# A change to a kernel

A Trainium2 kernel in raw Bass. Each change is traced through the code before it is run; then its result is given, and at the end why.

## The inputs

From the reference program:

~~~python
D_MODEL = 1024
BATCH = 1
SEQ = 512
DEPTH = 2
DEC_BATCH = 1
DEC_SEQ = 1024
PAST_LEN = 128
EPS = 1e-6
N_EVEN = (DEPTH + 1) // 2
N_ODD = DEPTH // 2
W_A = D_MODEL
S5_GROUP = 16
S5_GROUPS = W_A // S5_GROUP
S5_STATE = 64
MLA_HEADS = D_MODEL // 128
MLA_NOPE = 128
MLA_ROPE = 64
MLA_V = 128
W_B = MLA_HEADS * MLA_V
Q_LORA = (3 * D_MODEL) // 8
KV_LORA = D_MODEL // 4
ROPE_THETA = 10000.0
Q_BLOCK = 128
MLA_SCALE = (MLA_NOPE + MLA_ROPE) ** -0.5
W_C = D_MODEL
MLSTM_HEADS = 4
MLSTM_DH = W_C // MLSTM_HEADS
CONV_WIDTH = 3
CONV_PAD = CONV_WIDTH // 2
W_D = D_MODEL
GLA_HEADS = 4
GLA_DK_TOTAL = W_D // 2
GLA_DK = GLA_DK_TOTAL // GLA_HEADS
GLA_DV = W_D // GLA_HEADS
GATE_RANK = 16
GATE_TAU = 16.0
CHUNK = 64
EVEN_SPLITS = (W_A, W_A, Q_LORA, KV_LORA, MLA_ROPE, W_B)
IN_EVEN = sum(EVEN_SPLITS)
ODD_SPLITS = (W_C, W_C, W_C, W_C, 4 * MLSTM_HEADS, GLA_DK_TOTAL, GLA_DK_TOTAL, W_D, W_D, 2 * GATE_RANK)
IN_ODD = sum(ODD_SPLITS)
F32 = jnp.float32
~~~

The reference program's inputs, by name, type and shape:

~~~text
x_prompt: float32 [1, 512, 1024]
x_sample: float32 [1, 1024, 1024]
pre_norm: float32 [2, 1024]
post_norm: float32 [2, 1024]
e_w_in: float32 [1, 1024, 3776]
e_lam_re: float32 [1, 2, 64, 64]
e_lam_im: float32 [1, 2, 64, 64]
e_log_dt: float32 [1, 2, 64]
e_b_re: float32 [1, 2, 64, 64, 16]
e_b_im: float32 [1, 2, 64, 64, 16]
e_c_re: float32 [1, 2, 64, 16, 64]
e_c_im: float32 [1, 2, 64, 16, 64]
e_d_skip: float32 [1, 1024]
e_w_glu: float32 [1, 1024, 1024]
e_q_norm: float32 [1, 384]
e_w_uq: float32 [1, 384, 1536]
e_kv_norm: float32 [1, 256]
e_w_ukv: float32 [1, 256, 2048]
e_w_out: float32 [1, 2048, 1024]
o_w_in: float32 [1, 1024, 7216]
o_conv_w: float32 [1, 3, 1024]
o_conv_b: float32 [1, 1024]
o_w_q: float32 [1, 4, 256, 256]
o_w_k: float32 [1, 4, 256, 256]
o_gate_b: float32 [1, 16]
o_c_norm: float32 [1, 1024]
o_w_gate2: float32 [1, 2, 16, 512]
o_gate2_b: float32 [1, 2, 512]
o_d_norm: float32 [1, 1024]
o_w_out: float32 [1, 2048, 1024]
~~~

## The kernel

This version passes the check below. Parts that the changes do not touch are left out, as marked.

~~~python
from contextlib import ExitStack
import math
import numpy as np
import concourse.bass as bass
from concourse import mybir
F32 = mybir.dt.float32
F32R = mybir.dt.float32r
ALU = mybir.AluOpType
ACT = mybir.ActivationFunctionType
AX_X = mybir.AxisListType.X
AX_XY = mybir.AxisListType.XY
P = 128
D = 1024
KT = D // P
LP, LS = 512, 1024
T = LP + LS
# ... lines 17 to 24 left out
HEADS, NOPE, VD = 8, 128, 128
# ... lines 26 to 31 left out
MH, MD = 4, 256
# ... lines 33 to 38 left out
class Stage:
    def __init__(self, nc, tag):
        self.nc, self.tag, self.ctx, self.sems = nc, tag, ExitStack(), []
    def __enter__(self):
        return self
    def __exit__(self, *a):
        self.over()
    def over(self):
        for a, n in self.runs():
            self.nc.tensor.sem_clear(range(a, a + n))
        self.ctx.close()
    def runs(self):
        out = []
        for n in sorted(x.num for x in self.sems):
            if out and n == sum(out[-1]):
                out[-1][1] += 1
            else:
                out.append([n, 1])
        return out
    def sb(self, name, shape, dt=F32):
        return self.ctx.enter_context(self.nc.sbuf_tensor(f"{self.tag}_{name}", shape, dt))
    def ps(self, name, shape):
        return self.ctx.enter_context(self.nc.psum_tensor(f"{self.tag}_{name}", shape, F32))
    def sem(self, name):
        self.sems.append(self.ctx.enter_context(self.nc.semaphore(f"{self.tag}_{name}")))
        return self.sems[-1]
    def block(self):
        return self.nc.Block()
# ... lines 67 to 83 left out
            s.sb("ahead", [P, 35 * D + 64])
# ... lines 85 to 106 left out
class AttentionStart:
    KC = 5
    def __init__(self, nc, outer):
        with Stage(nc, "aw") as s:
            s.sb("ahead", [P, 35 * D + 64])
            self.cf = [s.sb(f"cf{u}", [P, self.KC, 512]) for u in range(2)]
            self.pos = s.sb("pos", [P, 2, LS])
            self.hraw = s.sb("hraw", [P, self.KC, P])
        self.first_in, self.second_in, self.pos_in, self.head_in = (
            outer.sem(x) for x in ("first_in", "second_in", "pos_in", "head_in"))
        self.y_out = [outer.sem(f"y_out{k}") for k in range(4)]
# ... lines 118 to 120 left out
def even_front(nc, d, after):
    NPAIR = G5 // 2
    Q = 2 * NPAIR
    TC = CH * GC
# ... lines 125 to 135 left out
    tiles += [("zb", E_ZB + k * P) for k in range(8)] + [("c", E_CQ + k * P) for k in range(5)]
    tiles += [("kr", E_CQ + QL + KVL)]
    NW = len(tiles)
    order = [(k, c) for c in range(3) for k in range(2)] + [(k, c) for k in range(2, NW) for c in range(3)]
    NG = len(order)
# ... lines 141 to 151 left out
    with Stage(nc, "ef") as s:
        hhi = s.sb("hhi", [P, KT, T], F32R)
        hlo = s.sb("hlo", [P, KT, T], F32R)
# ... lines 155 to 173 left out
        rows = s.sb("rows", [2 * GC, 2, 15, GC])
# ... lines 175 to 196 left out
        ring = [s.ps(f"ring{k}", [P, 512]) for k in range(3)]
# ... lines 198 to 202 left out
        after.bank = pb
        const_in, s5_in, warm_set, warm_done = (s.sem(x) for x in ("const_in", "s5_in", "warm_set", "warm_done"))
        x_in = [s.sem(f"x_in{u}") for u in range(4)]
        sq_done, ms_done, rt_done, rs_done, xn_done, tp_done, hf_done, hi_done, lo_done = (
# ... lines 207 to 221 left out
        with s.block() as block:
# ... lines 223 to 354 left out
            def _(act):
# ... lines 356 to 392 left out
                def block_diag(b):
# ... lines 394 to 396 left out
                    for h in range(2):
                        r = slice(64 * h, 64 * h + 64)
                        for x, sign in enumerate((1.0, -1.0)):
                            one = bp[r, x, 0, 0, TC - GC:TC]
                            both = bass.AP(one.tensor, one.offset, [one.ap[0], (TC + GC, 2), (TC, 2), (1, GC)])
# ... lines 402 to 499 left out
            def _(dve):
# ... lines 501 to 514 left out
                def gains(i):
                    dve.wait_ge(tp_done, i + 1)
                    if i >= 2:
                        dve.wait_ge(lo_done, i - 1)
# ... lines 519 to 690 left out
                def lag_rows(b):
# ... lines 692 to 700 left out
                    tt(rows[:, :, 7, :], mid[:, :, :], k4[:, :, 2 * TC - GC:2 * TC], ALU.add).then_inc(row_done, 1)
# ... lines 702 to 734 left out
            def _(pe):
# ... lines 736 to 742 left out
                def group(n):
                    k, c = order[n]
                    pe.wait_ge(wlo_done, k + 1)
                    pe.wait_ge(lo_done, 4 * (c + 1))
# ... lines 747 to 854 left out
def glu(nc, d, start, after):
    NW, NG, KC = D // W256, 6, 5
    TG = NW * NG
    chunk, F0 = start.CHUNK, start.F0
    order = [(0, h, c) for c in chunk for h in range(2)] + [(t, h, c) for t in range(1, NW) for h in range(2) for c in chunk]
    NORM, SQUARE = (8, 12, 18), (3, 7, 13)
    with Stage(nc, "gl") as s:
# ... lines 862 to 871 left out
        s.sb("gap", [P, 424])
# ... lines 873 to 875 left out
        ring = [s.ps(f"ring{k}", [P, 512]) for k in range(4)]
# ... lines 877 to 886 left out
        gs_done, y_done = s.sem("gs_done"), s.sem("y_done")
        y_out = after.y_out
# ... lines 889 to 894 left out
        def made(t, h):
            return KT + 2 * (t - 1) + h + 1 if t else KT
        with s.block() as block:
            @block.sync
            def _(sp):
# ... lines 900 to 902 left out
                def latents(i):
                    if i >= 2:
                        sp.wait_ge(cf_out[i % 2], 16)
                    sp.dma_start(cf[i % 2][:, :, :], d["q2"][0:KC * P, cut(chunk[i])].rearrange("(k p) t -> p k t", p=P)).then_inc(cf_in[i % 2], 16)
                def gated_in(g):
                    _, _, c = order[g]
                    rows, cols = place(g)
                    if g >= 4:
                        sp.wait_ge(y_out[g % 4], 16 * (g // 4))
                    sp.dma_start(gt[g % 4][:, :].rearrange("p (t n) -> p t n", t=4 if c else 8), branch(rows.start // P, c)).then_inc(gz_in[g % 4], 16)
                    sp.dma_start(za[g % 4][:, :], d["za"][rows, cols]).then_inc(gz_in[g % 4], 16)
# ... lines 914 to 926 left out
                for g in range(4, TG):
                    gated_in(g)
                    if g % NG == 0 and 2 <= g // NG + 1 < NW:
                        t = g // NG + 1
                        sp.wait_ge(w_ready, made(t - 2, 1))
                        weights(t)
                    if g - 5 in NORM:
                        i = NORM.index(g - 5)
                        sp.wait_ge(cn_done, KC * (i + 1))
                        sp.dma_start(d["q2"][0:KC * P, cut(chunk[i])].rearrange("(k p) t -> p k t", p=P), cf[i % 2][:, :, :]).then_inc(cf_out[i % 2], 16)
                        if i == 0:
                            latents(2)
                    if g == TG - 2:
                        sp.wait_ge(grp_done, 3 * NG)
                        sp.wait_ge(w_ready, made(2, 1))
                        for u, done in enumerate((after.first_in, after.second_in)):
                            sp.wait_ge(cf_out[u], 16)
                            sp.dma_start(after.cf[u][:, :, :], d["q2"][0:KC * P, cut(chunk[u])].rearrange("(k p) t -> p k t", p=P)).then_inc(done, 16)
                        for x in range(2):
                            sp.dma_start(after.pos[:, x, :], d["rope_fm"][x][:, LP:T]).then_inc(after.pos_in, 16)
                        sp.dma_start(after.hraw[:, 0:3, :], d["w_uq_nope"][:, 0:P].rearrange("(k p) n -> p k n", p=P)).then_inc(after.head_in, 16)
                        sp.dma_start(after.hraw[:, 3:5, :], d["e_w_ukv"][:, 0:P].rearrange("(k p) n -> p k n", p=P)).then_inc(after.head_in, 16)
# ... lines 949 to 951 left out
            def _(pool):
                def w_low(t):
                    u = t % 2
                    for h in range(2):
                        n = slice(h * P, (h + 1) * P)
                        pool.wait_ge(whi_done, made(t, h))
# ... lines 958 to 969 left out
            def _(act):
                def w_high(t):
                    u = t % 2
                    act.wait_ge(w_in[u], 16 * KT * ((t + 1) // 2))
                    if t >= 2:
                        act.wait_ge(grp_done, NG * (t - 1))
                        act.wait_ge(w_ready, made(t - 2, 1))
# ... lines 977 to 979 left out
                def high(i):
# ... lines 981 to 992 left out
                def gate(g):
# ... lines 994 to 996 left out
                    act.activation(sg[g % 2][:, :], start.bank[g] if g < 2 else ring[g % 4][:, :], ACT.Sigmoid).then_inc(sg_done, 1)
                for i in range(KT, 2 * KT):
                    high(i)
                for g in range(2):
                    gate(g)
                for i in range(2 * KT, 3 * KT):
                    high(i)
                w_high(1)
                for g in range(TG):
                    if g >= 2:
                        gate(g)
                    if g:
                        rows, cols = place(g - 1)
                        act.wait_ge(y_done, g)
                        act.dma_start(d["yt"][rows, cols], gt[(g - 1) % 4][:, :]).then_inc(y_out[(g - 1) % 4], 16)
# ... lines 1012 to 1017 left out
                rows, cols = place(TG - 1)
                act.wait_ge(y_done, TG)
                act.dma_start(d["yt"][rows, cols], gt[(TG - 1) % 4][:, :]).then_inc(y_out[(TG - 1) % 4], 16)
                after.stored(act, (0, 1))
            @block.vector
            def _(dve):
                def low(i):
                    j, k = divmod(i, KT)
# ... lines 1026 to 1033 left out
                def scaled(i):
# ... lines 1035 to 1039 left out
                    for k in range(KC):
# ... lines 1041 to 1044 left out
                for g in range(TG):
# ... lines 1046 to 1049 left out
                    dve.tensor_tensor(gt[g % 4][:, :], gt[g % 4][:, :], za[g % 4][:, :], ALU.mult).then_inc(y_done, 1)
# ... lines 1051 to 1055 left out
            def _(pe):
                def squares(i):
# ... lines 1058 to 1060 left out
                    if i >= 2:
                        pe.wait_ge(cn_done, KC * (i - 1))
# ... lines 1063 to 1071 left out
                for j in range(1, 3):
                    gh, gl = ghi[chunk[j]], glo[chunk[j]]
                    for f in range(KT):
                        pe.wait_ge(glo_done, j * KT + f + 1)
                        for h in range(2):
                            out, wc = ring[(2 * j + h) % 4][:, :], slice(h * P, (h + 1) * P)
# ... lines 1078 to 1082 left out
                for g in range(NG, TG):
# ... lines 1084 to 1087 left out
                    pe.wait_ge(w_ready, made(t, h))
                    pe.wait_ge(sg_done, g - 3)
                    wc = slice(h * P, (h + 1) * P)
                    for f in range(KT):
                        pe.matmul(ring[g % 4][:, :], whi[u][:, f, wc], ghi[c][:, f, :], start=(f == 0), stop=False)
                        pe.matmul(ring[g % 4][:, :], whi[u][:, f, wc], glo[c][:, f, :], start=False, stop=False)
                        mm = pe.matmul(ring[g % 4][:, :], wlo[u][:, f, wc], ghi[c][:, f, :], start=False,
                                       stop=(f == KT - 1))
                    mm.then_inc(grp_done, 1)
# ... lines 1097 to 1104 stand in the diff
        return 2 if n % 12 < 8 else 1
    def before(n):
        return n // 12 * 20 + sum(parts(x) for x in range(n % 12))
    def fillers(n):
        h, r = divmod(n, 12)
# ... lines 1110 to 1112 left out
        elif r == 2:
            out = [("q", h, 0)]
        elif r == 3:
            out = [("k", h, 0)]
        elif r == 5 and h % 2 == 0:
            out = [("v", h // 2, b) for b in range(2)]
        elif r == 8 and h + 1 < HEADS:
            out = [("k", h + 1, 1), ("k", h + 1, 2)]
        elif r in (9, 10) and h + 1 < HEADS:
# ... lines 1122 to 1130 left out
    for n in range(STEPS + 6):
        if 2 <= n < STEPS + 2:
            ring_items += [("t", n - 2, g) for g in range(parts(n - 2))]
        if n < STEPS:
            ring_items += fillers(n)
            proj += fillers(n)
    slot = {x: i for i, x in enumerate(ring_items)}
    made = {x: i + 1 for i, x in enumerate(proj)}
# ... lines 1139 to 1154 stand in the diff
            kr2 = o_.sb("kr2", [P, 2, T])
            rope = o_.sb("rope", [P, 2, LS])
            r1 = [o_.sb(f"r1{u}", [P, 512]) for u in range(2)]
            o_.sb("r2", [P, 2 * 512])
# ... lines 1159 to 1167 stand in the diff
        r2 = [o[:, :], sc[1][:, 512:1024]]
        const_in, third_in, rope_set, over = (s.sem(x) for x in ("const_in", "third_in", "rope_set", "over"))
        kr_in, kr_mul, kr_done, kr_hi, kr_split = (s.sem(x) for x in ("kr_in", "kr_mul", "kr_done", "kr_hi", "kr_split"))
        chi_done, clo_done = s.sem("chi_done"), s.sem("clo_done")
        hw_in, hhi_done, hlo_done, vw_in, vhi_done, vlo_done, rhi_done, rlo_done = (
            s.sem(x) for x in ("hw_in", "hhi_done", "hlo_done", "vw_in", "vhi_done", "vlo_done", "rhi_done", "rlo_done"))
        rw_in = [s.sem(f"rw_in{u}") for u in range(2)]
        pj_mm, ph_done, pl_done, rope_mm, sign_set, swap_done, rope_mul, rope_done = (
            s.sem(x) for x in ("pj_mm", "ph_done", "pl_done", "rope_mm", "sign_set", "swap_done", "rope_mul", "rope_done"))
        rope_out = [s.sem(f"rope_out{u}") for u in range(2)]
        qr_in, qr_hi, qr_done = s.sem("qr_in"), s.sem("qr_hi"), s.sem("qr_done")
        sc_done, mx_done, nm_done, exp_done, rs_done, pr_done, tr_done, hi_done, lo_done, o_done, y_done = (
            s.sem(x) for x in ("sc_done", "mx_done", "nm_done", "exp_done", "rs_done", "pr_done", "tr_done", "hi_done",
                               "lo_done", "o_done", "y_done"))
        z_in = [s.sem(f"z_in{u}") for u in range(3)]
        y_out = [s.sem(f"y_out{u}") for u in range(3)]
# ... lines 1184 to 1196 left out
            kind, h, c = x
            if kind == "v":
                return (vh if hi else vl)[:, 2 * c:2 * c + 2, :, :].rearrange("p n j v -> p (n j v)")
            return {"q": (qnl, qnh), "k": (knl, knh)}[kind][hi][:, cut(c)]
# ... lines 1201 to 1221 stand in the diff
                def rope_weights(p):
                    if p >= 2:
                        sp.wait_ge(rhi_done, p - 1)
                        sp.wait_ge(rlo_done, p - 1)
# ... lines 1226 to 1233 left out
                def query_rope(h):
                    if h:
                        sp.wait_ge(qr_hi, 2 * h)
                        sp.wait_ge(qr_done, 2 * h)
                    for x in range(2):
                        at = h // 2 * P + 64 * x + 32 * (h % 2)
# ... lines 1240 to 1256 stand in the diff
                start.stored(sp, (2, 3))
                sp.dma_start(ident[:, :], d["ident"][:, :]).then_inc(const_in, 16)
                sp.wait_ge(clo_done, 2)
                sp.dma_start(cf[0][:, :, :], d["q2"][0:KC * P, cut(chunk[2])].rearrange("(k p) t -> p k t", p=P)).then_inc(third_in, 16)
                sp.wait_ge(rope_set, 2)
                sp.wait_ge(hlo_done, 1)
                for a in range(2):
                    sp.dma_start(kr2[64 * a:64 * a + 64, :, :], d["q2"][KC * P:(KC + 1) * P, :].rearrange("(x p) t -> p x t", x=2)).then_inc(kr_in, 16)
                rope_weights(2)
                for p in range(4):
                    for c in chunk:
                        rope_store(p, c)
                    if p == 0:
                        for u in range(2):
                            sp.wait_ge(rope_out[u], 16 * (2 - u))
# ... lines 1272 to 1297 stand in the diff
                    pool.wait_ge(hhi_done, h + 1)
                    if h:
                        pool.wait_ge(pj_mm, made["k", h - 1, 0])
                    pool.tensor_tensor(hlo[:, :, :], (hraw if h else start.hraw)[:, :, :], hhi[:, :, :].bitcast(F32), ALU.subtract).then_inc(hlo_done, 1)
                def value_low(p):
                    pool.wait_ge(vhi_done, p + 1)
                    if p:
                        pool.wait_ge(pj_mm, made["v", p - 1, 1])
                    pool.tensor_tensor(wlv[:, :, :, :], vraw[:, :, :, :], whv[:, :, :, :].bitcast(F32), ALU.subtract).then_inc(vlo_done, 1)
# ... lines 1307 to 1318 left out
                def query_split(h, long):
                    t = slice(LP, T) if long else slice(0, LP)
# ... lines 1321 to 1337 left out
                for n in range(STEPS):
                    h, r = divmod(n, 12)
                    if r == 0:
                        query_split(h, False)
                    if r == 6 and h + 1 < HEADS:
                        head_low(h + 1)
                    if r == 7 and h % 2 == 1 and h + 1 < HEADS:
                        value_low((h + 1) // 2)
                    if r == 8 and h + 1 < HEADS:
                        query_split(h + 1, True)
            @block.scalar
            def _(act):
# ... lines 1350 to 1355 left out
                def head_high(h):
                    if h:
                        act.wait_ge(hw_in, 32 * h)
                        act.wait_ge(pj_mm, made["k", h - 1, 0])
                    else:
                        act.wait_ge(start.head_in, 32)
                    act.activation(hhi[:, :, :], (hraw if h else start.hraw)[:, :, :], ACT.Copy).then_inc(hhi_done, 1)
                def value_high(p):
                    act.wait_ge(vw_in, 32 * (p + 1))
                    if p:
                        act.wait_ge(pj_mm, made["v", p - 1, 1])
                    act.activation(whv[:, :, :, :], vraw[:, :, :, :], ACT.Copy).then_inc(vhi_done, 1)
# ... lines 1368 to 1372 left out
                def rope_swap(x):
# ... lines 1374 to 1377 left out
                    for a in range(2):
                        of, to = slice(64 * (1 - a), 64 * (2 - a)), slice(64 * a, 64 * (a + 1))
                        act.activation(r2[i % 2][to, :], ring[slot[x] % 3][of, :], ACT.Copy, scale=sign[of, :]).then_inc(swap_done, 1)
                def project_high(x):
                    act.wait_ge(pj_mm, made[x])
                    act.wait_ge(*reader(x))
                    act.activation(target(x, True), ring[slot[x] % 3][:, :], ACT.Copy).then_inc(ph_done, 1)
                def exponent(n):
                    u, ln = n % 3, tile_of(n)[2][1]
                    act.wait_ge(nm_done, n + 1)
                    if n >= 3:
                        act.wait_ge(tr_done, before(n - 2))
                    act.activation(pr[u][:, 0:ln], sc[n % 2][:, 0:ln], ACT.Exp, bias=st[u][:, 1:2],
                                   scale=MLA_SCALE, accum_out=st[u][:, 2:3]).then_inc(exp_done, 1)
                def scaled(n):
                    u, ln = n % 3, tile_of(n)[2][1]
                    act.wait_ge(rs_done, n + 1)
                    act.activation(pr[u][:, 0:ln], pr[u][:, 0:ln], ACT.Copy, scale=st[u][:, 3:4]).then_inc(pr_done, 1)
# ... lines 1396 to 1404 stand in the diff
                first_high(1, slice(0, 3))
                rope_high(0)
                latent_high(1)
                start.stored(act, (2, 3))
# ... lines 1409 to 1427 left out
                for n in range(STEPS + 2):
                    h, r = divmod(n, 12)
# ... lines 1430 to 1435 left out
                    if 1 <= n < STEPS + 1:
# ... lines 1437 to 1439 left out
                    if n < STEPS:
# ... lines 1441 to 1443 left out
                        if r == 5 and h + 1 < HEADS:
                            head_high(h + 1)
                        if r == 6 and h % 2 == 1 and h + 1 < HEADS:
                            value_high((h + 1) // 2)
                    if n == STEPS - 2:
                        ahead.high(act, 0)
            @block.vector
            def _(dve):
# ... lines 1452 to 1468 left out
                def query_rope(x):
# ... lines 1470 to 1477 left out
                    tt(by_position(r1[u][:, :], c), by_position(ring[slot[x] % 3][:, :], c), table(0, c), ALU.mult).then_inc(rope_mul, 1)
# ... lines 1479 to 1481 left out
                def project_low(x):
                    dve.wait_ge(ph_done, made[x])
                    dve.wait_ge(*reader(x))
                    tt(target(x, False), ring[slot[x] % 3][:, :], target(x, True).bitcast(F32), ALU.subtract).then_inc(pl_done, 1)
                def peak(n):
                    b, ln = st[n % 3], tile_of(n)[2][1]
# ... lines 1488 to 1490 left out
                    dve.tensor_reduce(b[:, 0:1], sc[n % 2][:, 0:ln], AX_X, ALU.max).then_inc(mx_done, 1)
                    dve.wait_ge(mx_done, n + 1)
                    dve.tensor_scalar(b[:, 1:2], b[:, 0:1], -MLA_SCALE, None, ALU.mult).then_inc(nm_done, 1)
                def inverse(n):
                    b = st[n % 3]
                    dve.wait_ge(exp_done, n + 1)
                    dve.reciprocal(b[:, 3:4], b[:, 2:3]).then_inc(rs_done, 1)
# ... lines 1498 to 1511 stand in the diff
                start.stored(dve, (2, 3))
                dve.memset(sign, 1.0).then_inc(sign_set, 1)
                dve.wait_ge(sign_set, 1)
                for a in (0, 96):
# ... lines 1516 to 1532 left out
                for n in range(STEPS + 6):
                    if n == 2:
                        for u in range(2):
                            dve.wait_ge(rope_out[u], 96)
                    if 1 <= n < STEPS + 1:
                        inverse(n - 1)
                    if 2 <= n < STEPS + 2:
# ... lines 1540 to 1549 stand in the diff
                    if n == STEPS - 2:
                        ahead.low(dve, 0)
            @block.tensor
            def _(pe):
                def free(x):
                    i = slot[x]
# ... lines 1556 to 1558 left out
                    if was[0] == "t":
                        pe.wait_ge(lo_done, before(was[1]) + was[2] + 1)
                    elif was[0] == "r":
                        pe.wait_ge(rope_mul, 2 * roped[was] + 1)
                    else:
                        pe.wait_ge(pl_done, made[was])
# ... lines 1565 to 1570 left out
                def project(x):
                    kind, h, c = x
                    free(x)
                    out = ring[slot[x] % 3]
                    if kind == "v":
                        pe.wait_ge(vlo_done, h + 1)
                        pe.wait_ge(clo_done, {2: 1, 3: 1, 4: 3, 5: 3}.get(c, 4))
                        for b in range(2):
                            t = slice((2 * c + b) * P, (2 * c + b + 1) * P)
                            mm = sums(out[:, b * 256:(b + 1) * 256].rearrange("p (j v) -> p j v", j=2),
                                      [((chi[:, 3 + k, t], clo[:, 3 + k, t]), (whv[:, k, :, :], wlv[:, k, :, :])) for k in range(2)])
                    else:
                        pe.wait_ge(hlo_done, h + 1)
                        pe.wait_ge(clo_done, 1 if kind == "k" and c == chunk[0] else chunk.index(c) + 2)
                        ks = range(3) if kind == "q" else range(3, KC)
                        mm = sums(out[:, :], [((hhi[:, k, :], hlo[:, k, :]), (chi[:, k, cut(c)], clo[:, k, cut(c)])) for k in ks])
                    mm.then_inc(pj_mm, 1)
                def rope_group(x):
# ... lines 1589 to 1592 left out
                    sums(ring[slot[x] % 3][:, :],
                         [((rhi[p % 2][:, k, :], rlo[p % 2][:, k, :]), (chi[:, k, cut(c)], clo[:, k, cut(c)])) for k in range(3)]).then_inc(rope_mm, 1)
                def scores(n, c):
                    h, t, (t0, ln) = tile_of(n)
                    r = n % 12
                    q = slice(t * P, (t + 1) * P)
                    if c == 0:
                        if r == 0:
                            pe.wait_ge(pl_done, made["q", h, 1] if h else made["q", 0, 2])
                            pe.wait_ge(qr_done, 2 * h + 1)
                            pe.wait_ge(kr_split, 3)
                        elif r == 4:
                            pe.wait_ge(pl_done, made["q", h, 2])
                        elif r == 8:
                            pe.wait_ge(pl_done, made["k", h, 0])
# ... lines 1608 to 1610 left out
                    elif n == 1:
                        pe.wait_ge(rope_done, 12)
                    out, k = sc[n % 2][:, cut(c)], slice(t0 + c * 512, t0 + (c + 1) * 512)
# ... lines 1614 to 1620 left out
                def turn(n, g):
                    if g == 0:
                        pe.wait_ge(pr_done, n + 1)
                    free(("t", n, g))
                    for c in range(4):
# ... lines 1626 to 1644 stand in the diff
                for x in opening:
                    (rope_group if x[0] == "r" else project)(x)
                pe.wait_ge(const_in, 16)
                for n in range(STEPS + 6):
                    for g in range(2):
                        if n < STEPS and g < parts(n):
# ... lines 1651 to 1658 stand in the diff
class FirstPass:
    NT1 = 3
    KO = 2 * D // P
    def __init__(self, nc, outer, tag, w_out, yt, even):
        self.w = w_out.rearrange("(k p) n -> p k n", p=P)
        self.wg = w_out.rearrange("(k g c) n -> k c g n", g=8, c=GC)
        self.yt = yt.rearrange("(k p) t -> p k t", p=P)
        self.even = even
        self.order = list(range(self.KO)) if even else [(k + KT) % self.KO for k in range(self.KO)]
        with Stage(nc, tag) as s:
# ... lines 1669 to 1673 left out
            if not even:
                s.sb("gap", [P, 4 * D])
# ... lines 1676 to 1681 left out
        self.bytes = 4 * (2 * D + 2 * 3 * self.KO * P + 3 * D)
# ... lines 1683 to 1686 left out
        self.loaded, self.made = (2, 1) if even else (5, 2)
        if not even:
            self.y_out = [outer.sem(f"y_out{u}") for u in range(4)]
    def piece(self, i):
        return self.xt[i // 2 % 2][:, i % 2 * 512:i % 2 * 512 + self.NT1 * P].rearrange("p (u t) -> p u t", u=self.NT1)
    def load(self, sp, i):
# ... lines 1693 to 1698 left out
        sp.dma_start(self.piece(i), self.yt[:, k, 0:self.NT1 * P].rearrange("p (u t) -> p u t", u=self.NT1)).then_inc(self.p_in[i % 4], 16)
    def high(self, act, i):
# ... lines 1701 to 1721 left out
class OddStart:
    NT0 = 4
    def __init__(self, outer):
# ... lines 1725 to 1727 left out
        (self.sq_done, self.ms_done, self.rt_done, self.rs_done, self.xn_done, self.tp_done, self.hf_done, self.hi_done,
         self.lo_done) = (outer.sem(x) for x in ("sq_done", "ms_done", "rt_done", "rs_done", "xn_done", "tp_done", "hf_done",
                                                 "hi_done", "lo_done"))
# ... lines 1731 to 1733 left out
class CellStart:
    G0 = 5
    CHUNK = (1, 2, 0)
    def __init__(self, nc, outer):
        with Stage(nc, "mw") as s:
            s.sb("q", [P, 6 * D])
            self.mb = s.sb("mb0", [P, 2, LS])
# ... lines 1741 to 1744 left out
            self.a = s.sb("a", [P, 2, T])
            self.cs = s.sb("cs", [P, MH, 2, NT, 2])
            self.mask = s.sb("mask", [P, 2, P])
            s.sb("gap", [P, 64])
            self.ahi, self.alo = (s.sb(x, [P, 2, T], F32R) for x in ("ahi", "alo"))
# ... lines 1750 to 1754 left out
    def part(self, g):
        i, m = divmod(g, 2)
        c = self.CHUNK[i]
        return i, slice(m * P, (m + 1) * P), slice(c * 512, (c + 1) * 512)
    def matrix(self, pe, out):
        for k in range(2):
            rows, cols = slice(k * P, (k + 1) * P), slice(k * MD, (k + 1) * MD)
# ... lines 1762 to 1767 left out
        _, wc, tc = self.part(g)
# ... lines 1769 to 1773 left out
def out_projection(nc, d, tag, pre, post, segments, even, odd=None):
    KO, NT1, order = pre.KO, pre.NT1, pre.order
    LAST = 4
    segs, first = [], 0
    for x, out, t0, n in segments:
# ... lines 1779 to 1782 left out
        s.sb("ahead", [P, pre.bytes // 4])
        w1raw = s.sb("w1raw", [P, 4, 2, 512])
    with Stage(nc, tag) as s:
        s.sb("ahead", [P, pre.bytes // 4 - 3 * D])
# ... lines 1787 to 1818 left out
        yt = d["yt"].rearrange("(k p) t -> p k t", p=P)
        if odd:
            hc_in, half_done, w1_in = s.sem("hc_in"), s.sem("half_done"), s.sem("w1_in")
            hhi, hlo = (x[:, 0:2, :, :].rearrange("p u (a k) t -> p (u a) k t", a=2) for x in (yhi, ylo))
            hraw = [raw[1][:, :].rearrange("p (k n) -> p k n", k=KT), w1raw[:, 2:4, 0, :].rearrange("p a (k n) -> p a k n", n=P)]
# ... lines 1824 to 1838 left out
        with s.block() as block:
            @block.sync
            def _(sp):
                def tile(m):
                    for b in range(2):
# ... lines 1844 to 1848 left out
                        sp.dma_start(raw[j % 3][:, :].rearrange("p (k t) -> p k t", k=KO // 2),
                                     yt[:, order[b * KT]:order[b * KT] + KT, m * P:(m + 1) * P]).then_inc(raw_in[j % 3], 16)
# ... lines 1851 to 1856 left out
                for i in range(pre.loaded, KO):
                    if not even and i == KT:
                        for u in range(4):
                            sp.wait_ge(pre.y_out[u], 16 * NT * MH // 4)
# ... lines 1861 to 1867 left out
                def h_load(i):
# ... lines 1869 to 1871 left out
                    if i >= 2:
                        sp.wait_ge(odd.lo_done, i - 1)
# ... lines 1874 to 1876 left out
                for m in range(2, total):
# ... lines 1878 to 1883 left out
                    if odd and m == total - 1:
                        h_load(1)
                        sp.wait_ge(ylo_done, 2 * (total - NT1) - 2)
                        sp.dma_start(hraw[0], d["gate_w"].rearrange("(k p) n -> p k n", p=P)).then_inc(odd.w_in, 16)
                    residual(m)
                if odd:
# ... lines 1890 to 1896 left out
                    for k in (2, 3):
                        sp.wait_ge(odd.lo_done, 6 - k)
# ... lines 1899 to 1901 left out
            def _(pool):
# ... lines 1903 to 1913 left out
                for i in range(OddStart.NT0 if odd else 0):
                    pool.wait_ge(odd.hi_done, i + 1)
                    pool.tensor_tensor(hlo[:, i, :, :], hx[i % 2][:, :].rearrange("p (k t) -> p k t", k=KT),
                                       hhi[:, i, :, :].bitcast(F32), ALU.subtract).then_inc(odd.lo_done, 1)
            @block.scalar
            def _(act):
# ... lines 1920 to 1926 left out
                def h_hi(i):
                    act.wait_ge(odd.hf_done, 2 * (i + 1))
                    act.wait_ge(mm_done, total - 2 + i // 2)
                    act.activation(hhi[:, i, :, :], hx[i % 2][:, :].rearrange("p (k t) -> p k t", k=KT), ACT.Copy).then_inc(odd.hi_done, 1)
                def w_hi(k):
# ... lines 1932 to 1937 left out
                    act.activation(hwhi[k], hraw[k], ACT.Copy).then_inc(odd.whi_done, 1)
# ... lines 1939 to 1967 left out
            def _(dve):
# ... lines 1969 to 1984 left out
                def w_lo(k):
                    dve.wait_ge(odd.whi_done, k + 1)
                    dve.tensor_tensor(hwlo[k], hraw[k], hwhi[k].bitcast(F32), ALU.subtract).then_inc(odd.wlo_done, 1)
# ... lines 1988 to 2017 left out
            def _(pe):
# ... lines 2019 to 2028 left out
                def first_group():
                    pe.wait_ge(odd.wlo_done, 1)
                    pe.wait_ge(odd.lo_done, OddStart.NT0)
# ... lines 2032 to 2072 left out
def odd_front(nc, d, start, cell):
# ... lines 2074 to 2080 left out
    NW = len(tiles)
    OUT_AT = (6, 8, 9, 11, 13)
    NT0 = OddStart.NT0
    order = [(k, c) for c in range(3) for k in range(4)] + [(k, c) for k in range(4, NW) for c in range(3)]
    NG = len(order)
# ... lines 2086 to 2088 left out
    def before(k):
        return k - 4 if k < 6 else k - 2
# ... lines 2091 to 2110 left out
    def slot(n):
# ... lines 2112 to 2127 left out
        s.sb("ahead", [P, 28 * D + 512])
        w23 = s.sb("w23", [P, 4, KT, P], F32R)
    with Stage(nc, "of") as s:
# ... lines 2131 to 2144 left out
        s.sb("gap", [P, 32 + 192])
# ... lines 2146 to 2148 left out
        sb_ = s.sb("sb", [P, NT, GV])
# ... lines 2150 to 2162 left out
        hhi, hlo = (start.h0[0], h1hi, h2hi), (start.h0[1], h1lo, h2lo)
        (w0hi, w1hi), (w0lo, w1lo) = start.w01
        stage, ahead = start.stage, start.raw23
# ... lines 2166 to 2183 left out
        ring = [s.ps(f"ring{k}", [P, 512]) for k in range(3)]
# ... lines 2185 to 2194 left out
        xn_done, tp_done, hf_done, hi_done, lo_done = start.xn_done, start.tp_done, start.hf_done, start.hi_done, start.lo_done
# ... lines 2196 to 2204 left out
        a_mm, am_mul, am_done, o_mm, osq_done, oms_done, ort_done, ors_done, y_done, y_mm, yo_done = (
            s.sem(n) for n in ("a_mm", "am_mul", "am_done", "o_mm", "osq_done", "oms_done", "ort_done", "ors_done", "y_done", "y_mm", "yo_done"))
        z_in = [s.sem(f"z_in{u}") for u in range(2)]
        y_out = [s.sem(f"y_out{u}") for u in range(2)]
# ... lines 2209 to 2215 left out
        with s.block() as block:
            @block.sync
            def _(sp):
# ... lines 2219 to 2249 left out
                def head_load(h):
# ... lines 2251 to 2254 left out
                    else:
                        sp.wait_ge(lo_done, NT)
# ... lines 2257 to 2262 left out
                def z_load(h, n):
                    g = h * NT + n
                    if n == 0:
                        for a in range(2):
                            wait_tile("zd", 2 * h + a)
                    if g >= 2:
                        sp.wait_ge(yo_done, 2 * (g - 1))
                    sp.dma_start(zg[g % 2][:, :, :], d["kn"][h * GV:(h + 1) * GV, n * P:(n + 1) * P].rearrange("(a p) t -> p a t", p=P)).then_inc(z_in[g % 2], 16)
                def y_store(h, n):
                    g = h * NT + n
                    sp.wait_ge(yo_done, 2 * (g + 1))
                    sp.dma_start(d["yt"][D + h * GV:D + (h + 1) * GV, n * P:(n + 1) * P].rearrange("(a p) t -> p a t", p=P),
                                 yo[g % 2][:, :, :]).then_inc(y_out[g % 2], 16)
# ... lines 2276 to 2301 left out
                def cell_load():
# ... lines 2303 to 2311 left out
                    for x in range(2):
                        sp.dma_start(cell.mb[:, x, :], d["mrow"][MH * (1 - x), LP:T].partition_broadcast(P)).then_inc(cell.mb_in, 16)
# ... lines 2314 to 2582 left out
            def _(dve):
# ... lines 2584 to 2660 left out
                def root_mean(h, n):
                    g = h * NT + n
                    w_ = st[g % 2]
# ... lines 2664 to 2946 left out
def mlstm(nc, d, ahead, start):
    NC, CW_ = LS // W256, W256
    SEGS = [(LP + CW_ * j, 2) for j in range(NC)] + [(0, LP // P)]
    NH = sum(nb for _, nb in SEGS)
    NS_ = 2 * NC
# ... lines 2952 to 2987 left out
    slot = {x: i for i, x in enumerate(ring_items)}
    with Stage(nc, "mh") as s:
# ... lines 2990 to 2995 left out
        s.sb("gap", [P, 3 * D - 32])
        oz = [s.sb(f"oz{u}", [P, 2, 2, P]) for u in range(4)]
        yt = [s.sb(f"yt{u}", [P, 2, P]) for u in range(4)]
# ... lines 2999 to 3014 left out
        ring = [s.ps(f"ring{u}", [P, 512]) for u in range(4)]
# ... lines 3016 to 3024 left out
        y_out = ahead.y_out
# ... lines 3026 to 3030 left out
        sq_done, ms_done, rt_done, rs_done, y_done, t_mm, oz_done, yt_done = (
# ... lines 3032 to 3046 left out
        with s.block() as block:
# ... lines 3048 to 3186 left out
            def _(act):
                def high(h, i):
# ... lines 3189 to 3217 left out
                def exps(k):
# ... lines 3219 to 3221 left out
                    x, t0 = (0, seg * CW_) if b < NS_ else (1, 0)
# ... lines 3223 to 3341 left out
            def _(dve):
# ... lines 3343 to 3347 left out
                def faded(h, g):
# ... lines 3349 to 3352 left out
                    t0 = 512 * i
# ... lines 3354 to 3364 left out
                def weighted(h, i):
                    dve.wait_ge(s_mm, 8 * h + i + 1)
                    src = at_ring("s", h, i)
                    for b in ((2 * i, 2 * i + 1) if i < NC else (NC + i,)):
                        seg, j = blocks[b]
                        mid, w, t0 = (j + 1) * P, width(seg), j * CW_ if b < NS_ else 0
# ... lines 3371 to 3414 left out
                def gated(g):
                    h = g // NH
                    if g == 0:
                        dve.wait_ge(gain_in, 16)
                    dve.wait_ge(t_mm, g + 1)
                    dve.wait_ge(oz_done, g + 1)
                    if g >= 4:
                        dve.wait_ge(y_out[g % 4], 16 * (g // 4))
                    for x in range(2):
                        dve.scalar_tensor_tensor(yt[g % 4][:, x, :], at_ring("t", g)[:, x * P:(x + 1) * P], gain[:, 2 * h + x:2 * h + x + 1],
                                                 gates(g, 0)[:, x, :], ALU.mult, ALU.mult).then_inc(yt_done, 1)
# ... lines 3426 to 3486 left out
            def _(pe):
# ... lines 3488 to 3522 left out
                def scores(h, i):
# ... lines 3524 to 3528 left out
                    for b in ((2 * i, 2 * i + 1) if i < NC else (NC + i,)):
                        seg, j = blocks[b]
                        t0, w = SEGS[seg][0], width(seg)
# ... lines 3532 to 3653 left out
def even_layer(nc, d):
# ... lines 3655 to 3660 left out
    ahead = FirstPass(nc, sems["ex"], "ew", d["e_w_out"], d["yt"], True)
# ... lines 3662 to 3669 left out
    ahead = FirstPass(nc, sems["oy"], "ow", d["o_w_out"], d["yt"], False)
# ... lines 3671 to 3673 left out
def odd_layer(nc, d):
    last, ahead = d["linked"]
# ... lines 3676 to 3763 left out
~~~

## The check

Each version is built for the chip and then run in the instruction-level simulator with its race detector on. The run must end, and the outputs must be finite and agree with the reference within bounds. A version can fail by a data race, a semaphore race, a deadlock, NaN or inf, wrong values, a read of memory that it has not written, or a refusal by the build. The simulator fills memory that was never written with NaN and refuses most reads of bytes that still belong to an earlier tile.

## Change 1, to the kernel above

~~~diff
--- before.py
+++ after.py
@@ -1097,8 +1097,9 @@
 def attention(nc, d, ahead, start):
     KC = 5
     STEPS = 12 * HEADS
+    QUADS = STEPS // 4
     chunk = (1, 2, 0)
-    local = [4 + r if r < 8 else r - 8 for r in range(12)]
+    local = [4, 5, 6, 7, 10, 11, 8, 9, 0, 1, 2, 3]
     def tile_of(n):
         return n // 12, local[n % 12], (LP, LS) if n % 12 < 8 else (0, LP)
     def parts(n):
@@ -1139,16 +1140,19 @@
     roped = {x: i for i, x in enumerate([x for x in opening if x[0] == "r"])}
     with Stage(nc, "at") as s:
         chi, clo = s.sb("chi", [P, KC, T], F32R), s.sb("clo", [P, KC, T], F32R)
-        vraw = s.sb("vraw", [P, 2, 2, VD])
+        with Stage(nc, "ar") as w_:
+            vraw = w_.sb("vraw", [P, 2, 2, VD])
+            w_.sb("high", [P, KC, P])
+            hraw = w_.sb("hraw", [P, KC, P])
+        wlv = s.sb("wlv", [P, 2, 2, VD], F32R)
         hhi, hlo = (s.sb(x, [P, KC, P], F32R) for x in ("hhi", "hlo"))
-        whv, wlv = (s.sb(x, [P, 2, 2, VD], F32R) for x in ("whv", "wlv"))
-        assert ahead.bytes <= 4 * (2 * KC * T + 2 * KC * P + 3 * 4 * VD)
+        whv = s.sb("whv", [P, 2, 2, VD], F32R)
+        assert ahead.bytes <= 4 * (2 * KC * T + 2 * KC * P + 2 * 4 * VD)
         ident = s.sb("ident", [P, P])
         st = [s.sb(f"st{u}", [P, 4]) for u in range(3)]
         qnh, qnl, qr, knh, knl, krh, krl = (s.sb(x, [P, T], F32R) for x in ("qnh", "qnl", "qr", "knh", "knl", "krh", "krl"))
         vh, vl = (s.sb(x, [P, NT, 2, VD], F32R) for x in ("vh", "vl"))
-        hraw = s.sb("hraw", [P, KC, P])
-        s.sb("gap", [P, 40])
+        zb = [s.sb(f"zb{u}", [P, 512]) for u in range(3)]
         cf, pos, pos_in = start.cf, start.pos, start.pos_in
         with Stage(nc, "ap") as o_:
             o_.sb("latents", [P, 2, KC, 512])
@@ -1159,9 +1163,8 @@
             rraw = [o_.sb(f"rraw{u}", [P, 3, P]) for u in range(2)]
             rhi, rlo = ([o_.sb(f"{x}{u}", [P, 3, P], F32R) for u in range(2)] for x in ("rhi", "rlo"))
         qrr = s.sb("qrr", [P, T])
-        zb, y = ([s.sb(f"{x}{u}", [P, 256]) for u in range(3)] for x in ("zb", "y"))
         pr = [s.sb(f"pr{u}", [P, LS]) for u in range(3)]
-        pth, ptl = ([s.sb(f"{x}{u}", [P, LS // P, 2, P], F32R) for u in range(2)] for x in ("pth", "ptl"))
+        pth, ptl = (s.sb(x, [P, 3, LS // P, 2, P], F32R) for x in ("pth", "ptl"))
         sc = [s.ps(f"sc{u}", [P, LS]) for u in range(2)]
         ring = [s.ps(f"ring{u}", [P, 512]) for u in range(3)]
         o = s.ps("o", [P, 512])
@@ -1201,21 +1204,18 @@
         def reader(x):
             kind, h, c = x
             if kind == "v":
-                return o_done, 12 * h - 6 + (4 if c >= 2 else 6) if h else 0
+                return o_done, 6 * h - 3 + (2 if c >= 2 else 3) if h else 0
             return sc_done, 12 * h - 12 + (8 if c else 12) if h else 0
         with s.block() as block:
             @block.sync
             def _(sp):
                 def head_weights(h):
-                    if h > 1:
-                        sp.wait_ge(hhi_done, h)
-                        sp.wait_ge(hlo_done, h)
+                    sp.wait_ge(pj_mm, made["k", h - 1, 0])
                     sp.dma_start(hraw[:, 0:3, :], wn[:, :, h * P:(h + 1) * P]).then_inc(hw_in, 16)
                     sp.dma_start(hraw[:, 3:5, :], wkv[:, :, 2 * h * P:(2 * h + 1) * P]).then_inc(hw_in, 16)
                 def value_weights(p):
                     if p:
-                        sp.wait_ge(vhi_done, p)
-                        sp.wait_ge(vlo_done, p)
+                        sp.wait_ge(pj_mm, made["v", p - 1, 1])
                     for j in range(2):
                         at = (2 * (2 * p + j) + 1) * P
                         sp.dma_start(vraw[:, :, j, :], wkv[:, :, at:at + P]).then_inc(vw_in, 16)
@@ -1240,17 +1240,18 @@
                         for a in range(2):
                             sp.dma_start(qrr[64 * a + 32 * x:64 * a + 32 * x + 32, :], d["qr"][at:at + 32, :]).then_inc(qr_in, 16)
                 def place(m):
-                    h, t, _ = tile_of(2 * m)
-                    return slice(h * P, (h + 1) * P), slice(t * P, (t + 2) * P)
+                    h, k = divmod(m, 3)
+                    t = (4, 8, 0)[k]
+                    return slice(h * P, (h + 1) * P), slice(t * P, (t + 4) * P)
                 def z_load(m):
                     rows, t = place(m)
                     if m >= 3:
-                        sp.wait_ge(y_done, m - 2)
+                        sp.wait_ge(y_out[m % 3], 16 * (m // 3))
                     sp.dma_start(zb[m % 3][:, :], d["zb"][rows, t]).then_inc(z_in[m % 3], 16)
                 def y_store(m):
                     rows, t = place(m)
                     sp.wait_ge(y_done, m + 1)
-                    sp.dma_start(d["yt"][D + rows.start:D + rows.stop, t], y[m % 3][:, :]).then_inc(y_out[m % 3], 16)
+                    sp.dma_start(d["yt"][D + rows.start:D + rows.stop, t], zb[m % 3][:, :]).then_inc(y_out[m % 3], 16)
                 rope_weights(0)
                 value_weights(0)
                 rope_weights(1)
@@ -1272,26 +1273,27 @@
                         sp.wait_ge(over, 1)
                         query_rope(0)
                         rope_weights(3)
-                for m in range(3):
+                for m in range(2):
                     z_load(m)
                 for n in range(STEPS + 6):
                     h, r = divmod(n, 12)
                     if h + 1 < HEADS and r == 2:
-                        head_weights(h + 1)
                         query_rope(h + 1)
                         if h % 2 == 1:
                             value_weights((h + 1) // 2)
-                    if n >= 5 and n % 2 == 1 and (n - 5) // 2 < STEPS // 2:
-                        m = (n - 5) // 2
+                    if h + 1 < HEADS and r == 4:
+                        head_weights(h + 1)
+                    if n >= 8 and n % 4 == 0:
+                        m = n // 4 - 2
                         y_store(m)
-                        if m + 3 < STEPS // 2:
-                            z_load(m + 3)
+                        if m + 2 < QUADS:
+                            z_load(m + 2)
                     if n == STEPS - 6:
                         sp.wait_ge(pj_mm, len(made))
                         for i in range(2):
                             ahead.load(sp, i)
                 for u in range(3):
-                    sp.wait_ge(y_out[u], 16 * STEPS // 6)
+                    sp.wait_ge(y_out[u], 16 * QUADS // 3)
             @block.gpsimd
             def _(pool):
                 def head_low(h):
@@ -1396,9 +1398,9 @@
                 def turned_high(n, g):
                     m = n // 2
                     act.wait_ge(tr_done, before(n) + g + 1)
-                    if m >= 2:
-                        act.wait_ge(o_done, m - 1)
-                    act.activation(pth[m % 2][:, 4 * g:4 * g + 4, n % 2, :],
+                    if m >= 3:
+                        act.wait_ge(o_done, (m - 3) // 2 + 1)
+                    act.activation(pth[:, m % 3, 4 * g:4 * g + 4, n % 2, :],
                                    ring[slot["t", n, g] % 3][:, :].rearrange("p (c q) -> p c q", q=P), ACT.Copy).then_inc(hi_done, 1)
                 head_high(0)
                 first_high(0, slice(3, KC))
@@ -1498,14 +1500,12 @@
                 def turned_low(n, g):
                     m = n // 2
                     dve.wait_ge(hi_done, before(n) + g + 1)
-                    tt(ptl[m % 2][:, 4 * g:4 * g + 4, n % 2, :], ring[slot["t", n, g] % 3][:, :].rearrange("p (c q) -> p c q", q=P),
-                       pth[m % 2][:, 4 * g:4 * g + 4, n % 2, :].bitcast(F32), ALU.subtract).then_inc(lo_done, 1)
+                    tt(ptl[:, m % 3, 4 * g:4 * g + 4, n % 2, :], ring[slot["t", n, g] % 3][:, :].rearrange("p (c q) -> p c q", q=P),
+                       pth[:, m % 3, 4 * g:4 * g + 4, n % 2, :].bitcast(F32), ALU.subtract).then_inc(lo_done, 1)
                 def gated(m):
                     dve.wait_ge(o_done, m + 1)
                     dve.wait_ge(z_in[m % 3], 16 * (m // 3 + 1))
-                    if m >= 3:
-                        dve.wait_ge(y_out[m % 3], 16 * (m // 3))
-                    tt(y[m % 3][:, :], o[:, 0:256], zb[m % 3][:, :], ALU.mult).then_inc(y_done, 1)
+                    tt(zb[m % 3][:, :], o[:, :], zb[m % 3][:, :], ALU.mult).then_inc(y_done, 1)
                 first_low(0, slice(3, KC))
                 first_low(1, slice(0, 3))
                 latent_low(1)
@@ -1540,10 +1540,10 @@
                         turned_low(n - 2, 0)
                     if n < STEPS:
                         peak(n)
+                    if n >= 8 and n % 4 == 0:
+                        gated(n // 4 - 2)
                     if 2 <= n < STEPS + 2 and parts(n - 2) == 2:
                         turned_low(n - 2, 1)
-                    if n >= 5 and n % 2 == 1 and (n - 5) // 2 < STEPS // 2:
-                        gated((n - 5) // 2)
                     if n < STEPS:
                         for x in fillers(n):
                             project_low(x)
@@ -1626,19 +1626,20 @@
                         mm = pe.transpose(ring[slot["t", n, g] % 3][:, c * P:(c + 1) * P], pr[n % 3][:, (4 * g + c) * P:(4 * g + c + 1) * P], ident[:, :])
                     mm.then_inc(tr_done, 1)
                 def values(m, half):
-                    h, t, (t0, ln) = tile_of(2 * m)
+                    h, t, (t0, ln) = tile_of(4 * m)
                     nb = ln // P
+                    both = (slice(0, 2), slice(0, 3, 2), slice(1, 3))[m % 3]
                     if half == 0:
-                        pe.wait_ge(lo_done, before(2 * m + 2))
+                        pe.wait_ge(lo_done, before(4 * m + 4))
                         if m % 6 == 0:
                             pe.wait_ge(pl_done, made["v", h // 2, 5])
-                        elif m % 6 == 4:
+                        elif m % 6 == 2:
                             pe.wait_ge(pl_done, made["v", h // 2, 1])
                         if m:
                             pe.wait_ge(y_done, m)
                     for c in range(half * nb // 2, (half + 1) * nb // 2):
                         for k, (a, b) in enumerate(((vh, pth), (vh, ptl), (vl, pth))):
-                            mm = pe.matmul(o[:, 0:256], a[:, t0 // P + c, h % 2, :], b[m % 2][:, c, :, :].rearrange("p a q -> p (a q)"),
+                            mm = pe.matmul(o[:, :], a[:, t0 // P + c, h % 2, :], b[:, both, c, :, :].rearrange("p s a q -> p s (a q)"),
                                            start=(c == 0 and k == 0), stop=(c == nb - 1 and k == 2))
                     if half:
                         mm.then_inc(o_done, 1)
@@ -1651,8 +1652,8 @@
                             scores(n, g)
                         if 2 <= n < STEPS + 2 and g < parts(n - 2):
                             turn(n - 2, g)
-                    if n >= 4 and (n - 4) // 2 < STEPS // 2:
-                        values((n - 4) // 2, n % 2)
+                    if n >= 6 and n % 4 >= 2:
+                        values(n // 4 - 1, n % 2)
                     if n < STEPS:
                         for x in fillers(n):
                             project(x)
~~~

### Trace

1. The diff, in order:
   - `local` permutes the long tiles to 4–7, 10, 11, 8, 9, and `QUADS = 24` appears.
   - `vraw` and `hraw` move into a closed stage `ar`. `wlv`, `hhi` and `hlo` then take those bytes. The assert shrinks, and `zb` becomes 3×512 ahead of `ap`.
   - `y` goes. `pth`/`ptl` get three slots in one tensor.
   - `reader` for "v", `head_weights`, `value_weights`, `place`, `z_load` and `y_store` change their waits. The SP loop goes by fours.
   - `turned_high`/`turned_low` use slot `m % 3`. `gated` multiplies in place into `zb`. `values` handles four tiles over 512 columns of `o`, and its trips move to n≥6.

2. Addresses, in floats per partition, counted from the stage base.
   - Old: chi/clo 15360, vraw 512, hhi/hlo 1280, whv/wlv 1024, ident 128, st 24 (three 16-byte tiles padded to 32 bytes), seven T tensors 10752, vh/vl 6144, hraw 640, gap 40. The sum is 35904, which equals `35 * D + 64`, so the padding assumption is confirmed.
   - New: chi/clo 15360; wlv 15360–15872; hhi to 16512; hlo to 17152; whv to 17664; ident 17792; st 17816; then 28568 and 34712; zb to 36248.
   - In `ar`, vraw is at 15360, `high` at 15872 and hraw at 16512. So vraw is exactly wlv and hraw is exactly hlo.
   - After `ap` closes: qrr to 37784, pr to 40856, pth to 47000, ptl to 53144. That is 212576 bytes. The Trainium skill gives about 208 KiB usable, so a few hundred bytes remain if the base is zero. No printed line puts anything below the base.
   - Assert: 4·(15360+1280+1024) = 70656 against `ahead.bytes` = 4·17408 = 69632. It holds.

3. Does the 344-float shift of `ap` damage `start.cf`, which stays at 35904?
   - `latents` is only a reservation, now 36248–41368. kr2 is at 41368–44440, still over pos (41024–43072) and start.hraw (to 43712), and its load keeps `rope_set` and `hlo_done`. rope starts at 44440, past both.
   - zb[2] (35736–36248) covers the first 344 floats of cf[0]. The opening now loads only m=0,1. z_load(2) follows `y_store(0)`, hence y_done 1, hence PE work that waited on `clo_done` 4 in the k chunk-0 filler at n=3. That orders it after the cf readers.

4. New overlaps of pth/ptl with the opening's buffers.
   - pth slot 2 (44952–47000) covers r1[0] (46488–47000), a DMA source, and ACT writes it. Its first write is turned_high(4), which needs pr of n=4 and so nm_done 5. DVE issues that after `dve.wait_ge(rope_out[u], 96)` at n=2. Ordered.
   - ptl slot 0 covers r1[1] and part of rraw. It is written by DVE after that same wait and after hi_done, which follows the opening's PE work.
   - pth slots 0 and 1 cover kr2. Their tr_done follows scores(0), which waited `kr_split` 3.
   - rraw itself moved by 344, and rope_weights(0), (1) run before `start.stored(sp, (2, 3))`. Where glu's gt[2], gt[3] lie is left out, so this stays open.

5. In-place low parts. hlo = hraw − hhi at identical addresses and shape reads each element before writing it.
   - Could DMA overwrite hlo while PE reads it? `head_weights(h)` waits `made["k", h - 1, 0]`. Fillers place q,h,0 at r=2 and k,h,0 at r=3, the head's last use of hlo, and the call moved to r=4, so the wait can be met. ACT reads at r=5, Pool writes at r=6, PE needs it at r=8.
   - `value_weights(p)` waits `made["v", p-1, 1]`, projected at r=5 of the even head and called at r=2 of the odd head. Closed.
   - `ahead.load` waits for every projection, so wlv, hhi, hlo and whv are all free.

6. Quads and slots. Quad 0 has pairs 0,1 in slots 0,1: `slice(0, 2)`. Quad 1 has pairs 2,3 in slots 2,0; `slice(0, 3, 2)` reads slot 0 (tiles 8,9) and then slot 2 (10,11), which the new `local` turns into 8–11. Quad 2 has pairs 4,5 in slots 1,2, tiles 0–3. `place` gives 4, 8, 0, and scores at r=4 waits for q chunk 2, which holds tiles 8–11. The order agrees for every head, since six pairs per head is a multiple of three.

7. Slot reuse. Pair 3 waits o_done (0)//2+1 = 1 (quad 0 held pair 0); pair 4 waits 1; pair 5 waits 2, since pair 2 is in quad 1. ACT writes pair 3 at step 8 and PE finishes quad 0 at step 7. ptl follows through hi_done. Pair 47 waits 23, as pair 44 is in quad 22.

8. Schedule and deadlock.
   - PE: `values(n // 4 - 1, ...)` at n=6,7 is quad 0; at 98,99 quad 23. Its wait `before(4m+4)` is 160 at the end, met by turned_low(95) at step 97.
   - DVE gated(m) runs at step 4m+8, after o_done m+1 from PE step 4m+7. PE quad m waits y_done m from DVE step 4m+4. At n=100 gated(23) runs; the loop ends at 101. No cycle.
   - reader "v": for pair p, c≥2 needs 6p−1 quads (PE step 24p−1, the old pair's step) and c<2 needs 6p (24p+3, before r=5). Both match the old steps.
   - `m % 6 == 2` is the even head's short quad, after v,1; the odd head shares that value pair.

9. zb in place. DVE reads one PSUM operand and one SBUF operand, output in SBUF. z_load(m) for m≥3 waits y_out[m%3] ≥ 16·(m//3), the store of m−3. z_load(3) comes after y_store(1), so store 0 has been issued. The final waits are 16·24//3 = 128, eight stores per slot. z_in is 16·(m//3+1). Each matches.

10. The matmul. `o` is [P, 512] fp32, one full bank. `start` occurs once per quad, at c=0, k=0, and the y_done wait protects the bank. Moving is [P, 2, 256] over F32R, 512 columns, within the limit. The output is 2-D where moving is 3-D; the v projection rearranges its output to match, but no printed line requires equal shapes. Element order agrees.

11. The riskiest new access is hraw loaded over hlo, closed by the pj_mm wait on k,h−1,0. What remains open is the narrow margin, the mixed matmul shapes and the unseen glu addresses. No printed line shows a fault, so the version is expected to pass.

Verdict before the run: it passes the check (chance of passing: 73 in 100).

### Result

The version passed the check. It also gave the right result on a Trainium2 chip.

## Why change 1 passed

A near version failed with a data race:

~~~text
RaceCondition: Single-core race (core 0)
WRITE(ar_vraw) without proper synchronization with prior op READ(gl_gt2) that updates ay_y_out2 to 96, but this WRITE only waited on ay_y_out2 >= 80. Both are SDMA packets (numbered per (queue, engine) ring, over the whole run, in the order their producers registered them): prior is packets on HWDGE queue of Activation (qActDynamicHW) engines 0,1,2,3,4,5,6,7,8,9,10,11,12,13,14,15 (#144 on engine 0); current is packets on HWDGE queue of SP (qSPDynamicHW) engines 0,1,2,3,4,5,6,7,8,9,10,11,12,13,14,15 (#401 on engine 0): different DMA queues, and nothing but a waited semaphore orders packets acro [cut]
[cut]
~~~

From that version to this one:

~~~diff
--- before.py
+++ after.py
@@ -1142,8 +1142,10 @@
         chi, clo = s.sb("chi", [P, KC, T], F32R), s.sb("clo", [P, KC, T], F32R)
         with Stage(nc, "ar") as w_:
-            w_.sb("highs", [P, KC * P + 4 * VD])
-            hraw, vraw = w_.sb("hraw", [P, KC, P]), w_.sb("vraw", [P, 2, 2, VD])
-        hhi, whv = s.sb("hhi", [P, KC, P], F32R), s.sb("whv", [P, 2, 2, VD], F32R)
-        hlo, wlv = s.sb("hlo", [P, KC, P], F32R), s.sb("wlv", [P, 2, 2, VD], F32R)
+            vraw = w_.sb("vraw", [P, 2, 2, VD])
+            w_.sb("high", [P, KC, P])
+            hraw = w_.sb("hraw", [P, KC, P])
+        wlv = s.sb("wlv", [P, 2, 2, VD], F32R)
+        hhi, hlo = (s.sb(x, [P, KC, P], F32R) for x in ("hhi", "hlo"))
+        whv = s.sb("whv", [P, 2, 2, VD], F32R)
         assert ahead.bytes <= 4 * (2 * KC * T + 2 * KC * P + 2 * 4 * VD)
         ident = s.sb("ident", [P, P])
~~~

The easiest place to break is the first load of `vraw`. SP calls `value_weights(0)` between `rope_weights(0)` and `rope_weights(1)`, and `start.stored(sp, (2, 3))` comes only later. At p = 0 `value_weights` waits for nothing, so its bytes must not be ones that `glu` is still storing from.

In this version `vraw` opens stage `ar`, directly after chi/clo: floats 15360–15872 per partition from the stage base, the bytes it had before the change. hhi, hlo and whv also keep their old places (15872, 16512, 17152), and only wlv moves onto `vraw`. The later user of 17152–17664 is whv. None of the ACT calls printed before `start.stored(act, (2, 3))` is `value_high(0)`.

The near version put 1152 floats of `highs` and then `hraw` first, so `vraw` fell on 17152–17664. Its message pairs the write of `ar_vraw` with a read of `gl_gt2` that brings `y_out2` to 96, while SP had waited for 80. The code gives both numbers: TG is 24, so `gated_in(22)` waits 16·5 = 80, and the store of group 22 is the sixth on that slot, 96.

The rule comes from the message: between different DMA queues only a waited semaphore orders. The Trainium skill's DMA page likewise names the completion semaphore as the author's ordering.

The trace in hindsight. The forecast was right. Step 1 is wrong in one detail: `place` holds no wait and `y_store` keeps `sp.wait_ge(y_done, m + 1)`, so what changes there is the column range and the tile that is stored. The verdict did not rest on that detail. The verdict rested on steps 5 to 9, whose counts agree with the code when recomputed. The main risk was only half reached: step 4 asked about the loads ahead of `start.stored(sp, (2, 3))` but named only rraw, not `value_weights(0)` between them. Step 2 had placed both old and new `vraw`, yet did not note that both begin at 15360, which would have closed it. The pass settles step 4's open question on the glu addresses, step 2's narrow margin and step 10's mixed matmul shapes. Step 7's "ACT writes pair 3 at step 8" rested on left-out ACT loop lines.

To carry over. When buffers are re-laid so that raw weights share bytes with their low parts, compare the old and new address of every tile whose first DMA is issued before the wait for the previous stage's stores.
